# A change to a kernel

A Trainium2 kernel in raw Bass. Each change is traced through the code before it is run; then its result is given, and at the end why.

## The inputs

From the reference program:

~~~python
D_MODEL = 1024
BATCH = 1
SEQ = 512
DEPTH = 1
CHUNK = 64
D_RNN = 1024
RNN_BLOCKS = 16
RNN_BLOCK_DIM = D_RNN // RNN_BLOCKS
CONV_WIDTH = 4
LRU_C = 8.0
N_HEADS = 16
N_KV_HEADS = 4
HEAD_DIM = 64
D_ATTN = N_HEADS * HEAD_DIM
D_KV = N_KV_HEADS * HEAD_DIM
IDX_HEADS = 8
IDX_DIM = 64
TOPK_MAX = 256
D_FF = 4 * D_MODEL
N_BRANCHES = 2
EPS = 1e-6
SPLITS = (D_RNN, D_RNN, D_ATTN, D_KV, D_KV, IDX_HEADS * IDX_DIM, IDX_DIM, IDX_HEADS, N_BRANCHES * D_MODEL)
D_IN = D_RNN + D_RNN + D_ATTN + D_KV + D_KV + IDX_HEADS * IDX_DIM + IDX_DIM + IDX_HEADS + N_BRANCHES * D_MODEL
MEM_LEN = 256
GLA_HEADS = 4
GLA_DK = 64
GLA_DV = 128
GLA_RANK = 16
GLA_TAU = 16.0
GLA_CHUNK = 64
SWA_HEADS = 8
SWA_KV_HEADS = 2
SWA_DH = 64
WINDOW = 128
REL_BUCKETS = 32
REL_MAX_DIST = 128
CROSS_HEADS = 4
CROSS_DH = D_MODEL // CROSS_HEADS
D_FF_2 = 2816
CONV_WIDTH_2 = 3
GLA_KW = GLA_HEADS * GLA_DK
GLA_VW = GLA_HEADS * GLA_DV
SWA_QW = SWA_HEADS * SWA_DH
SWA_KVW = SWA_KV_HEADS * SWA_DH
def setup_inputs(seed=0):
    out = dict(first_inputs(seed))
    for name, value in second_inputs(seed + 1).items():
        if name != "x":
            out[name + "_2"] = value
    return out
def setup_inputs(seed=0):
    import zlib
    import numpy as np
    out = dict(_drawn_inputs(seed))
    spreads = {}
    factors = {'norm1_w': 3.591,
     'rg_ba': 8.0,
     'rg_bx': 8.0,
     'q_norm_w': 8.0,
     'k_norm_w': 8.0,
     'idx_k_norm_w': 6.307,
     'gate_b': 8.0,
     'norm2_w': 2.814,
     'norm_mix_2': 4.761,
     'b_alpha_2': 3.636,
     'gla_gain_2': 8.0,
     'sinks_2': 45.048,
     'norm_cross_2': 8.0,
     'norm_mem_2': 8.0,
     'norm_ffn_2': 15.76,
     'conv_b_2': 32.405,
     'norm_final_2': 8.076}
    for name, (base, spread) in spreads.items():
        noise = np.random.default_rng([zlib.crc32(name.encode()), seed]).standard_normal(out[name].shape)
        drawn = base * np.exp(spread * noise) if base else spread * noise
        out[name] = __import__('jax').numpy.asarray(drawn.astype(out[name].dtype))
    for name, factor in factors.items():
        out[name] = (out[name] * factor).astype(out[name].dtype)
    return out
~~~

## The kernel

This version passes the check below. Parts that the changes do not touch are left out, as marked.

~~~python
from contextlib import ExitStack
import numpy as np
import concourse.bass as bass
from concourse import mybir
F32 = mybir.dt.float32
F32R = mybir.dt.float32r
BF16 = mybir.dt.bfloat16
I32 = mybir.dt.int32
ALU = mybir.AluOpType
ACT = mybir.ActivationFunctionType
AX = mybir.AxisListType.X
ds = bass.ds
P = 128
T = 512
D = 1024
KT = D // P
QT = T // P
MEM = 256
EPS = 1e-6
SLOTS = 4
PIECES = 4
# ... lines 22 to 30 stand in the diff
J_OUT = 65
J_FF = 73
J_IN2 = 137
J_OUT2 = 156
# ... lines 35 to 43 left out
for _name, _n in (("norm1", 8), ("conv_w", 32), ("conv_b", 8), ("ba", 8), ("bx", 8), ("lam", 8), ("qn", 1),
                  ("kn", 1), ("ikn", 1), ("gate_b", 16), ("norm2", 8), ("mix", 8), ("b_alpha", 2), ("gla", 1),
# ... lines 46 to 49 left out
UNSEEN = -2.0e38
TAKEN = -3.0e38
TOP_K = 128
Y_ATT = 9
ATT_ORDER = (3, 2, 1, 0)
# ... lines 55 to 60 stand in the diff
    def did(self, ins):
        ins.then_inc(self.sem, 1)
        self.n += 1
    def wait(self):
        self.eng.wait_ge(self.sem, self.more + self.n)
    def enter(self, i, per):
        self.more = self.more + i * per
        return self.n
    def leave(self, began, count, per, more):
        assert self.n - began == per, (self.n - began, per)
        self.n, self.more = began + per * count, more
def heads_of_tile(t):
    return (t, 4 + t) if t < 4 else (4 + t, 8 + t)
def build(nc, w_all, x_t, mem_t, vecs, consts, rg_w, consts2, row_table, out):
    with ExitStack() as ctx:
        def sb(name, shape, dt=F32):
            return ctx.enter_context(nc.sbuf_tensor(name, shape, dt))
        def sem(name):
            return ctx.enter_context(nc.semaphore(name))
# ... lines 80 to 82 left out
        a_hi = sb("a_hi", [P, KT, T], F32R)
        a_lo = sb("a_lo", [P, KT, T], F32R)
        b_hi = sb("b_hi", [P, KT, T], F32R)
        b_lo = sb("b_lo", [P, KT, T], F32R)
        vec = sb("vec", [P, NVEC])
        cst = sb("cst", [P, 4 * P + 8])
        ident = cst[:, 0:P]
# ... lines 90 to 96 left out
        rq = sb("rq", [P, QT, 16])
        small = sb("small", [P, 144])
        sq = sb("sq", [P, 2, T])
# ... lines 100 to 102 left out
        arena = sb("arena", [P, 38, T])
        x = arena[:, 30:38, :]
        def tiles(i, n=1):
            return arena[:, i:i + n, :]
        def flat(ap):
            return ap.rearrange("p a b -> p (a b)")
        p1 = tiles(0, 17)
        score = tiles(17, 3)
        kz = tiles(20, 4)
        vz = tiles(24, 4).rearrange("p g (t c) -> p g t c", c=P)
        keep = flat(tiles(28, 2)).bitcast(BF16).rearrange("p (t c) -> p t c", c=T)
        ikz = tiles(30, 2)
        rel = tiles(32, 2)
        q_raw = tiles(9, 8)
# ... lines 117 to 123 stand in the diff
        act_t = tiles(0, 2)
        act_s = tiles(2, 2)
        PAD = 8
        rx = [flat(tiles(32, 2))[:, 0:PAD + T], flat(tiles(34, 2))[:, 0:PAD + T]]
        rg = [arena[:, 0, :], arena[:, 1, :]]
# ... lines 129 to 135 stand in the diff
        in2_tile = [12] + list(range(12)) + list(range(13, 19))
        c2 = flat(tiles(27, 2))
        w_alpha = c2[:, 0:256]
        rel_rows = c2[:, 256:384]
# ... lines 140 to 169 left out
        job_ps = [ctx.enter_context(nc.psum_tensor(f"job{i}", [P, T], F32)) for i in range(2)]
        s_ps = [ctx.enter_context(nc.psum_tensor(f"score{i}", [P, T], F32)) for i in range(3)]
        t_ps = [ctx.enter_context(nc.psum_tensor(f"turn{i}", [P, T], F32)) for i in range(2)]
        o_ps = ctx.enter_context(nc.psum_tensor("o", [P, T], F32))
        rnn_ps = ((s_ps[0], s_ps[1]), (s_ps[2], o_ps))
        def score_of(qt):
            c = (0, P, 0, 0)[qt]
            return (s_ps[2], s_ps[2], s_ps[1], s_ps[0])[qt][:, c:c + P * (qt + 1)]
# ... lines 178 to 184 left out
        def s(name):
            if name not in SEMS:
                SEMS[name] = sem(name)
            return SEMS[name]
        def vcol(name, i=0, n=1):
            if isinstance(i, int):
                return vec[:, VEC[name] + i:VEC[name] + i + n]
            return vec[:, ds(i + VEC[name], n)]
        def at(t, i):
            return t[:, i, :] if isinstance(i, int) else flat(t[:, ds(i, 1), :])
# ... lines 195 to 217 left out
        iw = small[:, 64:96].rearrange("p (t h) -> p t h", h=8)
        top8 = small[:, 96:120]
        nmax, rsum, rinv = small[:, 120:124], small[:, 124:128], small[:, 128:132]
# ... lines 221 to 229 left out
        def _(pe):
            mm, tp = nc.tensor.matmul, nc.tensor.transpose
            def block_of(k, kts, hi, lo, n=T, last=7, pieces=False):
                sl, ps = k % SLOTS, bank(k)
# ... lines 234 to 243 left out
            def open_job(k, m=0):
                if not early(k, m):
                    pe.wait_ge(s("lo_ready"), m * (4 * PIECES) + (k + 1) * PIECES)
                if not (isinstance(m, int) and k + 4 * m < 5):
                    pe.wait_ge(s("job_taken"), 4 * m + (k - 1) if k > 6 else 2)
            def job(k, hi, lo, m=0, n=T, last=7, tiles_ready=None):
                open_job(k, m)
                if tiles_ready is None:
                    block_of(k, range(last + 1), hi, lo, n, last, early(k, m)).then_inc(s("job_done"), 1)
                    return
                counts, base = tiles_ready
                for kt in range(last + 1):
                    pe.wait_ge(counts, base + kt + 1)
                    ins = block_of(k, [kt], hi, lo, n, last, early(k, m))
                ins.then_inc(s("job_done"), 1)
# ... lines 259 to 265 left out
            def spread(ps, col, tokens=QT, rows=slice(0, P)):
                for t in range(tokens):
                    ins = mm(ps[rows, t * P:t * P + P],
                             rcol[:, t, col:col + 1].to_broadcast([P, rows.stop - rows.start]),
                             ident, start=True, stop=True)
# ... lines 271 to 283 left out
            pe.wait_ge(s("qk_sq"), 1)
            sum_stat(sq[:, 0], 22, halves).then_inc(s("ik_sum"), 1)
# ... lines 286 to 291 left out
            spread(t_ps[0], 1).then_inc(s("qk_spread"), 1)
# ... lines 293 to 295 left out
            pe.wait_ge(s("job_taken"), 5)
            for n in range(24):
                t, h = 1 + n // 8, n % 8
                if n >= 3:
# ... lines 300 to 307 stand in the diff
            job(J_Q, a_hi, a_lo)
            pe.wait_ge(s("ik_normed"), 1)
            pe.wait_ge(s("iw_ready"), 1)
            pe.wait_ge(s("qk_inv"), 2)
            for c in range(2):
                spread(t_ps[c], 4 + 2 * c, rows=slice(0, 64))
                spread(t_ps[c], 5 + 2 * c, rows=slice(64, 128)).then_inc(s("qk_spread"), 1)
            for k in range(8):
                job(J_Q + k + 1, a_hi, a_lo)
                pe.wait_ge(s("qk_sq"), k + 4)
                for t in range(QT):
# ... lines 319 to 396 stand in the diff
                        job(k + c, hi, lo, m=i + m, n=n, last=last, tiles_ready=tiles_ready if c == 0 else None)
            jobs8(J_G1, a_hi, a_lo)
            jobs8(J_OA, b_hi, b_lo, tiles_ready=(s("ylo_ready"), 0))
            jobs8(J_OUT, a_hi, a_lo, tiles_ready=(s("mlo_ready"), 0))
            job(J_FF, b_hi, b_lo, tiles_ready=(s("xlo_ready"), 8))
            norm_sum(1)
            norm_job(2, J_FF + 1, b_hi, b_lo)
            for c in range(2, 8):
                job(J_FF + c, b_hi, b_lo)
# ... lines 406 to 479 left out
            for h in range(4):
                ps = (o_ps, s_ps[1])[h % 2]
# ... lines 482 to 581 left out
            def turn_values(c):
                pe.wait_ge(s("job_taken"), J_MEM + 8 + 2 * c + 2)
                pe.wait_ge(s("cr_pt"), 2 * min(c + 2, 4))
                for kk in range(2):
                    for e in range(2):
                        ins = tp(t_ps[0][:, (e * 2 + kk) * P:(e * 2 + kk + 1) * P],
                                 c_vt[:, 2 * c + kk, e * P:e * P + P], ident)
                ins.then_inc(s("cv_turned"), 1)
# ... lines 590 to 674 left out
        def _(act):
            fn = nc.scalar.activation
            def split(k, m=0):
                sl = k % SLOTS
                act.wait_ge(raw_landed[sl], 16 * m + 16 * (k // SLOTS + 1))
                if not (isinstance(m, int) and k + 4 * m < SLOTS):
                    act.wait_ge(s("job_done"), 4 * m + (k - 3))
                fn(w_hi[:, sl], raw[:, sl], ACT.Copy).then_inc(s("hi_ready"), 1)
# ... lines 683 to 696 left out
            def load_x():
                for c in range(4):
                    act.dma_start(x[:, 2 * c:2 * c + 2, :],
                                  x_t[2 * c:2 * c + 2].rearrange("k p t -> p k t")).then_inc(x_landed[c], 16)
# ... lines 701 to 723 left out
            act.wait_ge(s("job_taken"), 1)
            act.wait_ge(s("acc_done"), 8)
            fn(sq[:, 0, :], p1[:, 0, :], ACT.Square).then_inc(s("qk_sq"), 1)
            split(6)
            act.wait_ge(s("ik_sum"), 1)
            fn(rcol[:, :, 1], sums[:, :, 22], ACT.Sqrt, scale=1.0 / 64, bias=eps).then_inc(s("qk_root"), 1)
            act.wait_ge(s("iw_turned"), 1)
            fn(iw, t_ps[1][:].rearrange("p (t c) -> p t c", c=P)[:, :, 64:72], ACT.Copy,
               scale=float((64 ** -0.5) * (8 ** -0.5))).then_inc(s("iw_ready"), 1)
# ... lines 733 to 737 left out
            for n in range(24):
                t = 1 + n // 8
                act.wait_ge(s("idx_mm"), n + 1)
                if n >= 2:
                    act.wait_ge(s("idx_acc"), n - 1)
                fn(rel[:, n % 2, 0:P * (t + 1)], s_ps[n % 3][:, 0:P * (t + 1)], ACT.Relu).then_inc(s("idx_relu"), 1)
# ... lines 744 to 753 stand in the diff
                for c in range(4):
# ... lines 755 to 859 stand in the diff
            with act.Fori(0, 2) as i:
                for c in range(4):
                    split(J_G1 + 3 + c, i)
                    fn(at(b_hi, i * 4 + c), at(y_att, i * 4 + c), ACT.Copy).then_inc(s("yhi_ready"), 1)
                    act.wait_ge(s("job_taken"), i * 4 + (J_G1 + c + 1))
                    fn(at(sg1, i * 4 + c), at(sg1, i * 4 + c), ACT.Tanh, scale=0.5,
                       bias=scol(56, i * 4 + c)).then_inc(s("sg_ready"), 1)
            with act.Fori(0, 2) as i:
                for c in range(4):
                    split(J_OA + 3 + c, i)
                    act.wait_ge(s("mix_ready"), i * 4 + (c + 1))
                    fn(at(a_hi, i * 4 + c), at(mix, i * 4 + c), ACT.Copy, scale=0.5).then_inc(s("mhi_ready"), 1)
            for f in range(8):
                split(J_OUT + 3 + f)
                act.wait_ge(s("job_taken"), J_OUT + f + 1)
                prep(1, f, "norm2", b_hi)
            def ff_hidden(c, g, i):
                n = g * 8 + i * 4 + (c + 1)
                act.wait_ge(s("job_taken"), g * 16 + i * 4 + (J_FF + c + 1))
                fn(act_s[:, c % 2, :], act_t[:, c % 2, :], ACT.Square).then_inc(s("ff_sq"), 1)
                fn(at(a_hi, i * 4 + c), act_t[:, c % 2, :], ACT.Square).then_inc(s("fhi_ready"), 1)
# ... lines 881 to 1061 left out
            def take_turned(c):
                for e in range(2):
                    act.wait_ge(s("cr_turn"), 2 * c + e + 1)
                    fn(c_pt[c][e], t_ps[e][:], ACT.Copy).then_inc(s("cr_pt"), 1)
# ... lines 1066 to 1108 left out
            def ff2_pair(p, job0, i, f, m):
                for u in range(2):
                    act.wait_ge(s("job_taken"), i * 4 + (job0 + u + 1))
                    col = i * 2 + (22 * u + p)
                    fn(f_c[u], f_u[u][:, PAD:PAD + T], ACT.Identity, scale=vcol("conv_w2", col + 88),
                       bias=vcol("conv_b2", col)).then_inc(s("f_head"), 1)
# ... lines 1115 to 1118 left out
            k, done = J_FF2, 0
            for gi, g in enumerate(FF2_GROUPS):
# ... lines 1121 to 1134 left out
                k, done = k + 2 * g, done + g
# ... lines 1136 to 1153 left out
        def _(dve):
            v = nc.vector
            st = Steps(dve, s("dve_step"))
            did, settle = st.did, st.wait
            def stt(out_, a, sc, b, op0=ALU.mult, op1=ALU.mult):
                return v.scalar_tensor_tensor(out=out_, in0=a, scalar=sc, in1=b, op0=op0, op1=op1)
            def tt(out_, a, b, op):
                return v.tensor_tensor(out_, a, b, op)
            def ts(out_, a, s1, s2=None, op0=ALU.mult, op1=ALU.bypass):
                if s2 is None:
                    return v.tensor_scalar(out_, a, s1, None, op0)
                return v.tensor_scalar(out_, a, s1, s2, op0, op1)
            def done(k, m=0):
                dve.wait_ge(s("job_done"), 4 * m + (k + 1))
            def take(k, dst, m=0, w=T, by=None):
                done(k, m)
                tt(dst, bank(k)[:, 0:w], rstd[:] if by is None else by, ALU.mult).then_inc(s("job_taken"), 1)
# ... lines 1171 to 1174 left out
            def add_square(n, f):
                dve.wait_ge(s("sq_ready"), 8 * n + f + 1)
                if f == 0:
                    v.tensor_copy(acc[:], sq[:, 0, :]).then_inc(s("acc_done"), 1)
                else:
                    dve.wait_ge(s("acc_done"), 8 * n + f)
                    tt(acc[:], acc[:], sq[:, f % 2, :], ALU.add).then_inc(s("acc_done"), 1)
# ... lines 1182 to 1184 left out
            def lo_part(n, f, name, hi, lo):
                dve.wait_ge(s("xhi_ready"), 8 * n + f + 1)
                stt(lo[:, f, :], x[:, f, :], vcol(name, f), hi[:, f, :].bitcast(F32), ALU.mult,
                    ALU.subtract).then_inc(s("xlo_ready"), 1)
# ... lines 1189 to 1195 left out
            did(ts(small[:, 8:16], vcol("lam", 0, 8), -1.0, 0.0, ALU.mult, ALU.max))
            dve.wait_ge(s("lam_step"), 3)
            settle()
            did(tt(small[:, 8:16], small[:, 8:16], small[:, 0:8], ALU.add))
# ... lines 1200 to 1205 stand in the diff
            did(tt(kqn, vcol("kn"), vcol("qn"), ALU.mult))
            v.memset(kz, 0.0).then_inc(s("kv_zeroed"), 1)
            v.memset(vz, 0.0).then_inc(s("kv_zeroed"), 1)
            did(v.memset(ikz, 0.0))
            norm_inverse(1)
            take(J_IK, p1[:, 0, :])
            take(J_IQ, p1[:, 1, :])
            take(J_IQ + 1, p1[:, 2, :])
            dve.wait_ge(s("qk_root"), 1)
            v.reciprocal(rcol[:, :, 1], rcol[:, :, 1]).then_inc(s("qk_inv"), 1)
            take(J_IQ + 2, p1[:, 3, :])
            dve.wait_ge(s("qk_spread"), 1)
            dve.wait_ge(s("job_taken"), 1)
            settle()
            stt(ikz[0:64, 0, :], p1[0:64, 0, :], vcol("ikn")[0:64], t_ps[0][0:64, :]).then_inc(s("ik_normed"), 1)
# ... lines 1221 to 1223 left out
            for n in range(24):
# ... lines 1225 to 1227 left out
                if h == 0:
                    ts(score[:, t - 1, 0:w], rel[:, n % 2, 0:w], iw[:, t, h:h + 1]).then_inc(s("idx_acc"), 1)
                else:
                    dve.wait_ge(s("idx_acc"), n)
                    stt(score[:, t - 1, 0:w], rel[:, n % 2, 0:w], iw[:, t, h:h + 1], score[:, t - 1, 0:w],
                        ALU.mult, ALU.add).then_inc(s("idx_acc"), 1)
            dve.wait_ge(s("idx_acc"), 24)
# ... lines 1235 to 1246 stand in the diff
                    for t in range(3):
                        did(v.max(top8[:, 8 * t:8 * t + 8], score[:, t, 0:P * (t + 2)]))
                    settle()
                    for t in range(3):
# ... lines 1251 to 1257 stand in the diff
                    did(stt(kz[0:64, 2 * c, :], p1[0:64, J_K + c, :], kqn[0:64], t_ps[c][0:64, :]))
                    stt(kz[64:128, 2 * c + 1, :], p1[64:128, J_K + c, :], kqn[64:128],
                        t_ps[c][64:128, :]).then_inc(s("k_normed"), 1)
            settle()
            did(v.memset(keep[:, 0, 0:64], 0.0))
            did(v.tensor_copy(keep[:, 0, 64:P], masked))
            for t in (1, 2, 3):
                w = P * (t + 1)
                did(ts(keep[:, t, 0:w], score[:, t - 1, 0:w], (UNSEEN + TAKEN) / 2, MASKED, ALU.is_gt, ALU.mult))
            dve.wait_ge(s("qk_root"), 3)
# ... lines 1268 to 1364 stand in the diff
                    dve.wait_ge(s("yhi_ready"), i * 4 + (c + 1))
                    tt(at(b_lo, i * 4 + c), at(y_att, i * 4 + c), at(b_hi, i * 4 + c).bitcast(F32),
                       ALU.subtract).then_inc(s("ylo_ready"), 1)
            with dve.Fori(0, 2) as i:
                began = st.enter(i, 0)
                for c in range(4):
                    n = i * 4 + (c + 1)
                    f = i * 4 + c
                    done(J_OA + c, i)
                    dve.wait_ge(s("sg_ready"), n)
                    stt(at(sg1, f), at(sg1, f), 1.0, job_ps[(J_OA + c) % 2][:], ALU.add, ALU.mult).then_inc(
                        s("job_taken"), 1)
                    dve.wait_ge(s("job_taken"), i * 4 + (J_OA + c + 1))
                    tt(at(mix, f), at(mix, f), at(sg1, f), ALU.add).then_inc(s("mix_ready"), 1)
                    dve.wait_ge(s("mhi_ready"), n)
                    stt(at(a_lo, f), at(mix, f), 0.5, at(a_hi, f).bitcast(F32), ALU.mult,
                        ALU.subtract).then_inc(s("mlo_ready"), 1)
                st.leave(began, 2, 0, 0)
            def add_to_x(k, f):
                done(k)
                tt(x[:, f, :], x[:, f, :], job_ps[k % 2][:], ALU.add).then_inc(s("job_taken"), 1)
# ... lines 1386 to 1647 left out
            for gi, g in enumerate(FF2_GROUPS):
# ... lines 1649 to 1651 left out
                first = 1 if gi == 0 else 0
                with dve.Fori(first, g // 2) as i:
                    began = st.enter(i - first if first else i, 4)
# ... lines 1655 to 1670 left out
            for f in range(8):
                stt(o_out[:, f, :], x[:, f, :], vcol("final", f), rstd[:]).then_inc(s("out_ready"), 1)
def pack(w, cols=None):
    k, c = w.shape
    if c % P:
        w = np.concatenate([w, np.zeros((k, P - c % P), w.dtype)], axis=1)
    return w.reshape(k // P, P, -1, P).transpose(2, 1, 0, 3).reshape(-1, P, k)
def columns(a):
    return a.reshape(-1, P).T
def interleave(a, b):
    return np.stack([a, b], axis=1).reshape((-1,) + a.shape[1:])
def layout(i):
    f32 = np.float32
    w = i["w_in"][0]
    cuts = np.cumsum((1024, 1024, 1024, 256, 256, 512, 64, 8))
    rx, rg, q, k, v, iq, ik, iw, g = np.split(w, cuts, axis=1)
    heads = [h for t in range(8) for h in heads_of_tile(t)]
    q = q.reshape(D, 16, 64)[:, heads].reshape(D, D)
# ... lines 1689 to 1696 stand in the diff
    w2 = i["w_in_2"][0]
    gq, gk, gv, gr, ga, sq, sk, sv = np.split(w2, np.cumsum((256, 256, 512, 512, 16, 512, 128)), axis=1)
    swa = [t + 4 * half for t in range(4) for half in range(2)]
    sq = sq.reshape(D, 8, 64)[:, swa].reshape(D, 512)
    wo2 = i["w_out_2"][0]
    wo2 = np.concatenate([wo2[:512], wo2[512:].reshape(8, 64, D)[swa].reshape(512, D)], axis=0)
    jobs += [pack(a) for a in (ga, gq, gk, gv, gr, sq, sk, sv, wo2, i["w_q_c_2"][0], i["w_k_c_2"][0],
                               i["w_v_c_2"][0], i["w_o_c_2"][0])]
    up = pack(i["w_up_2"][0])
# ... lines 1706 to 1726 left out
    rg_w = np.zeros((8, P, 2 * P), f32)
# ... lines 1728 to 1732 left out
    first = (p < 64) + 0 * np.arange(64)
# ... lines 1734 to 1766 left out
~~~

## The check

Each version is built for the chip and then run in the instruction-level simulator with its race detector on. The run must end, and the outputs must be finite and agree with the reference within bounds. A version can fail by a data race, a semaphore race, a deadlock, NaN or inf, wrong values, a read of memory that it has not written, or a refusal by the build. The simulator fills memory that was never written with NaN and refuses most reads of bytes that still belong to an earlier tile.

## Change 1, to the kernel above

~~~diff
--- before.py
+++ after.py
@@ -22,9 +22,9 @@
 J_IK = 0
 J_IQ = 1
 J_K = 5
-J_V = 7
-J_Q = 9
-J_RNN = 17
+J_Q = 7
+J_RNN = 15
+J_V = 31
 J_MIX = 33
 J_G1 = 49
 J_OA = 57
@@ -55,6 +55,7 @@
 MASKED = -1.0e30
 GELU_A = 0.7978845608028654
 GELU_B = 0.044715
+GELU_ROOT = (GELU_A * GELU_B) ** 0.5
 class Steps:
     def __init__(self, eng, sem):
         self.eng, self.sem, self.n, self.more = eng, sem, 0, 0
@@ -117,7 +118,7 @@
         y_att = tiles(Y_ATT, 8)
         prob = tiles(30, 4)
         prob_t = tiles(34, 4)
-        q_now = tiles(17, 2)
+        v_raw = tiles(34, 2)
         mix = tiles(0, 8)
         gate = arena[:, 19, :]
         sg1 = tiles(20, 8)
@@ -129,7 +130,7 @@
         rc = [arena[:, 2, :], arena[:, 3, :]]
         rr = [arena[:, 4, :], arena[:, 5, :]]
         ri = [arena[:, 6, :], arena[:, 7, :]]
-        ra = [arena[:, 36, :], arena[:, 37, :]]
+        ra = [arena[:, 17, :], arena[:, 18, :]]
         rt = [arena[:, 8, :], arena[:, 19, :]]
         rgw = tiles(30, 2)[:, :, 0:2 * P]
         in2 = tiles(0, 19)
@@ -300,8 +301,6 @@
                     pe.wait_ge(s("idx_relu"), n - 2)
                 mm(s_ps[n % 3][:, 0:P * (t + 1)], p1[:, J_IQ + h // 2, t * P:t * P + P],
                    ikz[:, h % 2, 0:P * (t + 1)], start=True, stop=True).then_inc(s("idx_mm"), 1)
-            job(J_V, a_hi, a_lo)
-            job(J_V + 1, a_hi, a_lo)
             for c in range(2):
                 pe.wait_ge(s("qk_sq"), c + 2)
                 sum_stat(sq[:, 1 - c], 16 + 2 * c, halves).then_inc(s("qk_sum"), 1)
@@ -319,78 +318,70 @@
                     ins = mm(sums[:, t, 2 * k:2 * k + 2], sq[:, (k + 1) % 2, t * P:t * P + P], halves,
                              start=True, stop=True)
                 ins.then_inc(s("qk_sum"), 1)
-            turn_v = [t_ps[0], t_ps[1]]
-            pe.wait_ge(s("k_normed"), 2)
-            for c in range(2):
-                for t in range(QT):
-                    ins = tp(turn_v[c][:, t * P:t * P + P], p1[:, J_V + c, t * P:t * P + P], ident)
-                ins.then_inc(s("v_turned"), 1)
             job(J_RNN + 1, a_hi, a_lo)
             pe.wait_ge(s("qk_root"), 3)
-            def rnn_gates(u, i):
-                pe.wait_ge(s("conv_done"), i * 2 + (u + 1))
-                pe.wait_ge(s("rgw_landed"), (i + 1) * 16)
+            def rnn_gates(f):
+                u = f % 2
+                pe.wait_ge(s("conv_done"), f + 1)
+                pe.wait_ge(s("rgw_landed"), (f // 2 + 1) * 16)
                 for c in range(2):
                     ins = mm(rnn_ps[u][c][:], rgw[:, u, c * P:c * P + P], rc[u], start=True, stop=True)
                 ins.then_inc(s("rnn_mm"), 1)
-            def rnn_body(i, ahead):
-                job(J_RNN + 2, a_hi, a_lo, m=i)
-                job(J_RNN + 3, a_hi, a_lo, m=i)
-                rnn_gates(0, i)
-                if ahead:
-                    job(J_RNN + 4, a_hi, a_lo, m=i)
-                    rnn_gates(1, i)
-                    job(J_RNN + 5, a_hi, a_lo, m=i)
-            with pe.Fori(0, 3) as i:
-                rnn_body(i, True)
-            rnn_body(3, False)
-            rnn_gates(1, 3)
-            def head(kvt, i, hh):
-                u, half = hh // 2, hh % 2
-                n, m0 = kvt * 8 + hh, i * 4
-                k, m = J_MIX + n, i
+            for i in range(4):
+                k = J_RNN + 4 * i
+                job(k + 2, a_hi, a_lo)
+                job(k + 3, a_hi, a_lo)
+                rnn_gates(2 * i)
+                job(k + 4, a_hi, a_lo)
+                rnn_gates(2 * i + 1)
+                job(k + 5, a_hi, a_lo)
+            def turn_values():
+                for c in range(2):
+                    pe.wait_ge(s("job_taken"), J_V + c + 1)
+                    for t in range(QT):
+                        ins = tp(t_ps[c][:, t * P:t * P + P], v_raw[:, c, t * P:t * P + P], ident)
+                    ins.then_inc(s("v_turned"), 1)
+            def head(j):
+                f, half, kvt = j // 2, j % 2, j // 8
+                k = J_MIX + j
                 hi, lo = (a_hi, a_lo) if half == 0 else (b_hi, b_lo)
-                def scores(qt, ps):
-                    w = P * (qt + 1)
-                    mm(ps, q_now[:, u, qt * P:qt * P + P], kz[:, 2 * kvt + half, 0:w],
+                for qt in ATT_ORDER:
+                    mm(score_of(qt), q_raw[:, f, qt * P:qt * P + P], kz[:, 2 * kvt + half, 0:P * (qt + 1)],
                        start=True, stop=True).then_inc(s("att_mm"), 1)
-                if half == 0:
-                    pe.wait_ge(s("q_copied"), i * 2 + (kvt * 4 + u + 1))
-                for qt in ATT_ORDER:
-                    scores(qt, score_of(qt))
-                if hh == 1:
-                    pe.wait_ge(s("rlo_ready"), 8)
-                open_job(k, m)
+                if j == 0:
+                    turn_values()
+                open_job(k)
                 block_of(k, range(0, 4), hi, lo)
-                pe.wait_ge(s("att_prob"), m0 * 4 + (4 * n + 1))
+                if j == 0:
+                    pe.wait_ge(s("vz_ready"), 2)
+                pe.wait_ge(s("att_prob"), 4 * j + 1)
                 for kt in range(4):
                     ins = tp(t_ps[0][:, kt * P:kt * P + P], prob[:, 3, kt * P:kt * P + P], ident)
                 ins.then_inc(s("att_turn"), 1)
-                pe.wait_ge(s("att_prob"), m0 * 4 + (4 * n + 2))
+                pe.wait_ge(s("att_prob"), 4 * j + 2)
                 for kt in range(3):
                     ins = tp(s_ps[1][:, kt * P:kt * P + P], prob[:, 2, kt * P:kt * P + P], ident)
                 ins.then_inc(s("att_turn"), 1)
+                if j == 1:
+                    pe.wait_ge(s("rlo_ready"), 8)
                 block_of(k, range(4, 6), hi, lo)
-                pe.wait_ge(s("att_prob"), m0 * 4 + (4 * n + 4))
+                pe.wait_ge(s("att_prob"), 4 * j + 4)
                 for kt in range(2):
                     tp(t_ps[1][:, P + kt * P:2 * P + kt * P], prob[:, 1, kt * P:kt * P + P], ident)
                 tp(t_ps[1][:, 0:P], prob[:, 0, 0:P], ident).then_inc(s("att_turn"), 1)
                 block_of(k, range(6, 8), hi, lo).then_inc(s("job_done"), 1)
-                pe.wait_ge(s("turn_act"), m0 * 2 + (2 * n + 2))
-                pe.wait_ge(s("turn_dve"), m0 + (n + 1))
-                if half == 0:
-                    pe.wait_ge(s("att_out"), i * 2 + (kvt * 4 + u + 1))
+                pe.wait_ge(s("turn_act"), 2 * j + 2)
+                pe.wait_ge(s("turn_dve"), j + 1)
+                if half == 0 and f >= 1:
+                    pe.wait_ge(s("att_out"), f)
                 for kt in range(4):
                     ins = mm(o_ps[:, kt * P:T], vz[:, 2 * kvt + half, kt, :], prob_t[:, kt, kt * P:T],
                              start=half == 0 and kt == 0, stop=half == 1 and kt == 3, skip_group_check=True)
                 ins.then_inc(s("att_pv"), 1)
-            pe.sem_inc(s("att_pv"), 1)
             pe.wait_ge(s("rnn_tanh"), 8)
             pe.wait_ge(s("k_normed"), 2)
-            for kvt in range(2):
-                with pe.Fori(0, 2) as i:
-                    for hh in range(4):
-                        head(kvt, i, hh)
+            for j in range(16):
+                head(j)
             def jobs8(k, hi, lo, m=0, tiles_ready=None, n=T, last=7):
                 with pe.Fori(0, 2) as i:
                     for c in range(4):
@@ -744,10 +735,8 @@
                 if n == 12:
                     act.wait_ge(s("job_taken"), J_K + 1)
                     fn(sq[:, 1, :], p1[:, J_K, :], ACT.Square).then_inc(s("qk_sq"), 1)
-            split(10)
             act.wait_ge(s("job_taken"), J_K + 2)
             fn(sq[:, 0, :], p1[:, J_K + 1, :], ACT.Square).then_inc(s("qk_sq"), 1)
-            split(11)
             act.wait_ge(s("qk_sum"), 2)
             fn(rcol[:, :, 4:8], sums[:, :, 16:20], ACT.Sqrt, scale=1.0 / 64, bias=eps).then_inc(s("qk_root"), 1)
             with act.Fori(0, 2) as i:
@@ -755,105 +744,107 @@
                     split(J_Q + 3 + c, i)
                     act.wait_ge(s("job_taken"), i * 4 + (J_Q + c + 1))
                     act.wait_ge(s("qk_sum"), i * 4 + (c + 1))
-                    fn(sq[:, (c + 1) % 2, :], at(p1, i * 4 + (J_Q + c)), ACT.Square).then_inc(s("qk_sq"), 1)
-            act.wait_ge(s("kv_zeroed"), 2)
-            for c in range(2):
-                act.wait_ge(s("v_turned"), c + 1)
-                v4 = t_ps[c][:].rearrange("p (t c) -> p t c", c=P)
-                fn(vz[:, 2 * c, :, 0:64], v4[:, :, 0:64], ACT.Copy)
-                fn(vz[:, 2 * c + 1, :, 64:128], v4[:, :, 64:128], ACT.Copy).then_inc(s("vz_ready"), 1)
+                    fn(sq[:, (c + 1) % 2, :], at(q_raw, i * 4 + c), ACT.Square).then_inc(s("qk_sq"), 1)
             act.wait_ge(s("qk_sum"), 10)
             fn(rq[:], sums[:, :, 0:16], ACT.Sqrt, bias=eps64).then_inc(s("qk_root"), 1)
             split(J_RNN + 3)
             split(J_RNN + 4)
-            def conv_head(u, i):
-                act.wait_ge(s("job_taken"), i * 4 + (J_RNN + 2 * u + 1))
-                f = i * 2 + u
+            def scol(c0, f):
+                return small[:, c0 + f:c0 + f + 1] if isinstance(f, int) else small[:, ds(f + c0, 1)]
+            def conv_head(f):
+                u = f % 2
+                act.wait_ge(s("job_taken"), J_RNN + 2 * f + 1)
+                if f >= 2:
+                    act.wait_ge(s("rnn_m"), f - 1)
                 fn(rc[u], rx[u][:, PAD:PAD + T], ACT.Identity, scale=vcol("conv_w", f + 24),
                    bias=vcol("conv_b", f)).then_inc(s("conv_head"), 1)
-            def gelu_square(u, i):
-                act.wait_ge(s("job_taken"), i * 4 + (J_RNN + 2 * u + 2))
-                fn(sq[:, u, :], rg[u], ACT.Square).then_inc(s("gelu_sq"), 1)
-            def rnn_decay(u, i):
-                f, n = i * 2 + u, i * 2 + (u + 1)
-                act.wait_ge(s("rnn_mm"), n)
-                fn(rr[u], rnn_ps[u][0][:], ACT.Tanh, scale=0.5, bias=half_ba_at(f)).then_inc(s("act_step"), 1)
-                fn(ri[u], rnn_ps[u][1][:], ACT.Tanh, scale=0.5, bias=half_bx_at(f)).then_inc(s("rnn_tanh"), 1)
-                act.wait_ge(s("rnn_tanh"), n)
-                fn(ra[u], rr[u], ACT.Exp, scale=half_lam_at(f), bias=half_lam_at(f)).then_inc(s("act_step"), 1)
-                fn(rr[u], rr[u], ACT.Tanh, scale=neg_half_lam_at(f), bias=neg_half_lam_at(f)).then_inc(
-                    s("rnn_a"), 1)
-            def scol(c0, f):
-                return small[:, ds(f + c0, 1)]
-            def half_lam_at(f):
-                return scol(16, f)
-            def neg_half_lam_at(f):
-                return scol(24, f)
-            def half_ba_at(f):
-                return scol(32, f)
-            def half_bx_at(f):
-                return scol(40, f)
-            def rnn_pair(i, ahead):
-                act.dma_start(rgw, rg_w[ds(i * 2, 2)].rearrange("f p c -> p f c")).then_inc(
-                    s("rgw_landed"), 16)
-                conv_head(0, i)
-                gelu_square(0, i)
-                split(J_RNN + 5, i)
-                conv_head(1, i)
-                split(J_RNN + 6, i)
-                gelu_square(1, i)
-                rnn_decay(0, i)
-                if ahead:
-                    split(J_RNN + 7, i)
-                rnn_decay(1, i)
-                for u in range(2):
-                    act.wait_ge(s("gelu_p"), i * 2 + (u + 1))
-                    fn(sq[:, u, :], sq[:, u, :], ACT.Tanh).then_inc(s("gelu_tanh"), 1)
-                if ahead:
-                    split(J_RNN + 8, i)
-                for u in range(2):
-                    act.wait_ge(s("rnn_m"), i * 2 + (u + 1))
-                    fn(rt[u], rt[u], ACT.Sqrt, scale=0.25).then_inc(s("rnn_root"), 1)
-                for u in range(2):
-                    act.wait_ge(s("rnn_y"), i * 2 + (u + 1))
-                    fn(at(b_hi, i * 2 + u), rt[u], ACT.Copy).then_inc(s("rhi_ready"), 1)
-            def q_copy(tile):
-                for u in range(2):
-                    fn(q_now[:, u, :], at(q_raw, tile + u), ACT.Copy).then_inc(s("q_copied"), 1)
-            with act.Fori(0, 3) as i:
-                rnn_pair(i, True)
-            q_copy(0)
-            rnn_pair(3, False)
-            act.sem_inc(s("att_out"), 1)
-            def two_pairs(kvt, i):
-                for hh in range(4):
-                    n, half, f = kvt * 8 + hh, hh % 2, i * 2 + (kvt * 4 + hh // 2)
-                    split(J_MIX + n + 3, i)
-                    for e, qt in enumerate(ATT_ORDER):
-                        w = P * (qt + 1)
-                        act.wait_ge(s("att_max"), i * 16 + (4 * n + e + 1))
-                        fn(prob[:, qt, 0:w], prob[:, qt, 0:w], ACT.Exp, bias=nmax[:, qt:qt + 1], scale=-1.0,
-                           accum_out=rsum[:, qt:qt + 1]).then_inc(s("att_exp"), 1)
-                    for e, qt in enumerate((3, 2)):
-                        act.wait_ge(s("att_turn"), i * 12 + (3 * n + e + 1))
-                        if e == 0:
-                            act.wait_ge(s("att_pv"), i * 4 + (n + 1))
-                        fn(prob_t[:, 0:qt + 1, qt * P:qt * P + P],
-                           (t_ps[0], s_ps[1])[e][:, 0:P * (qt + 1)].rearrange("p (k c) -> p k c", c=P),
-                           ACT.Copy).then_inc(s("turn_act"), 1)
-                    if half == 0:
-                        act.wait_ge(s("job_taken"), i * 4 + (J_MIX + n + 1))
-                        act.wait_ge(s("params_ready"), 1)
-                        fn(gate, gate, ACT.Tanh, scale=0.5, bias=scol(48, f)).then_inc(s("gate_ready"), 1)
-                    else:
-                        act.wait_ge(s("att_pv"), i * 4 + (n + 2))
-                        fn(at(arena, f + Y_ATT), o_ps[:], ACT.Copy).then_inc(s("att_out"), 1)
-            with act.Fori(0, 2) as i:
-                two_pairs(0, i)
-                q_copy(i * 2 + 2)
-            two_pairs(1, 0)
-            q_copy(6)
-            two_pairs(1, 1)
+            def gelu_square(f):
+                act.wait_ge(s("job_taken"), J_RNN + 2 * f + 2)
+                fn(sq[:, f % 2, :], rg[f % 2], ACT.Square, scale=GELU_ROOT).then_inc(s("gelu_sq"), 1)
+            def gelu_tanh(f):
+                act.wait_ge(s("gelu_p"), f + 1)
+                fn(sq[:, f % 2, :], sq[:, f % 2, :], ACT.Tanh).then_inc(s("gelu_tanh"), 1)
+            def rnn_decay(f):
+                u = f % 2
+                act.wait_ge(s("rnn_mm"), f + 1)
+                if f >= 2:
+                    act.wait_ge(s("rlo_ready"), f - 1)
+                fn(rr[u], rnn_ps[u][0][:], ACT.Tanh, scale=0.5, bias=scol(32, f)).then_inc(s("act_step"), 1)
+                fn(ri[u], rnn_ps[u][1][:], ACT.Tanh, scale=0.5, bias=scol(40, f)).then_inc(s("rnn_tanh"), 1)
+                act.wait_ge(s("rnn_tanh"), f + 1)
+                fn(ra[u], rr[u], ACT.Exp, scale=scol(16, f), bias=scol(16, f)).then_inc(s("act_step"), 1)
+                fn(rt[u], rr[u], ACT.Exp, scale=scol(8, f), bias=scol(8, f)).then_inc(s("act_step"), 1)
+                fn(rr[u], rr[u], ACT.Tanh, scale=scol(24, f), bias=scol(24, f)).then_inc(s("rnn_a"), 1)
+            def rnn_root(f):
+                act.wait_ge(s("rnn_m"), f + 1)
+                fn(rt[f % 2], rt[f % 2], ACT.Sqrt, scale=0.25).then_inc(s("rnn_root"), 1)
+            def rnn_high(f):
+                act.wait_ge(s("rnn_y"), f + 1)
+                fn(b_hi[:, f, :], rt[f % 2], ACT.Copy).then_inc(s("rhi_ready"), 1)
+            conv_head(0)
+            for i in range(4):
+                k, f = J_RNN + 4 * i, 2 * i
+                act.dma_start(rgw, rg_w[f:f + 2].rearrange("f p c -> p f c")).then_inc(s("rgw_landed"), 16)
+                gelu_square(f)
+                split(k + 5)
+                conv_head(f + 1)
+                split(k + 6)
+                gelu_square(f + 1)
+                rnn_decay(f)
+                gelu_tanh(f)
+                split(k + 7)
+                rnn_decay(f + 1)
+                gelu_tanh(f + 1)
+                split(k + 8)
+                if i < 3:
+                    conv_head(f + 2)
+                rnn_root(f)
+                rnn_root(f + 1)
+                if i < 3:
+                    rnn_high(f)
+                    rnn_high(f + 1)
+            def values():
+                for c in range(2):
+                    act.wait_ge(s("v_turned"), c + 1)
+                    v4 = t_ps[c][:].rearrange("p (t c) -> p t c", c=P)
+                    fn(vz[:, 2 * c, :, 0:64], v4[:, :, 0:64], ACT.Copy)
+                    fn(vz[:, 2 * c + 1, :, 64:128], v4[:, :, 64:128], ACT.Copy).then_inc(s("vz_ready"), 1)
+            def exponentials(j):
+                for e, qt in enumerate(ATT_ORDER):
+                    w = P * (qt + 1)
+                    act.wait_ge(s("att_max"), 4 * j + e + 1)
+                    fn(prob[:, qt, 0:w], prob[:, qt, 0:w], ACT.Exp, bias=nmax[:, qt:qt + 1], scale=-1.0,
+                       accum_out=rsum[:, qt:qt + 1]).then_inc(s("att_exp"), 1)
+            def take_turned(j):
+                for e, qt in enumerate((3, 2)):
+                    act.wait_ge(s("att_turn"), 3 * j + e + 1)
+                    if e == 0 and j >= 1:
+                        act.wait_ge(s("att_pv"), j)
+                    fn(prob_t[:, 0:qt + 1, qt * P:qt * P + P],
+                       (t_ps[0], s_ps[1])[e][:, 0:P * (qt + 1)].rearrange("p (k c) -> p k c", c=P),
+                       ACT.Copy).then_inc(s("turn_act"), 1)
+            act.wait_ge(s("kv_zeroed"), 2)
+            act.wait_ge(s("params_ready"), 1)
+            for j in range(16):
+                f, half = j // 2, j % 2
+                split(J_MIX + j + 3)
+                if j == 0:
+                    values()
+                exponentials(j)
+                if j == 0:
+                    rnn_high(6)
+                take_turned(j)
+                if j == 0:
+                    rnn_high(7)
+                if half == 0:
+                    act.wait_ge(s("job_taken"), J_MIX + j + 1)
+                    fn(gate, gate, ACT.Tanh, scale=0.5, bias=scol(48, f)).then_inc(s("gate_ready"), 1)
+                else:
+                    act.wait_ge(s("att_pv"), j + 1)
+                    fn(y_att[:, f, :], o_ps[:], ACT.Copy).then_inc(s("att_out"), 1)
+            act.wait_ge(s("att_pv"), 16)
+            act.wait_ge(s("att_out"), 8)
+            load_x()
             act.wait_ge(s("att_pv"), 17)
             act.wait_ge(s("att_out"), 9)
             load_x()
@@ -1200,6 +1191,8 @@
             settle()
             did(ts(half_lam, small[:, 8:16], -4.0))
             did(ts(neg_half_lam, small[:, 8:16], 4.0))
+            settle()
+            did(ts(small[:, 8:16], small[:, 8:16], -8.0))
             did(ts(half_ba, vcol("ba", 0, 8), 0.5))
             did(ts(half_bx, vcol("bx", 0, 8), 0.5))
             ts(half_gb, vcol("gate_b", 0, 16), 0.5).then_inc(s("params_ready"), 1)
@@ -1235,12 +1228,10 @@
             for t in (1, 2, 3):
                 w = P * (t + 1)
                 did(tt(score[:, t - 1, w - 64:w], score[:, t - 1, w - 64:w], unseen, ALU.add))
-            for k in (J_V, J_V + 1):
-                take(k, p1[:, k, :])
             dve.wait_ge(s("qk_root"), 2)
             v.reciprocal(rcol[:, :, 4:8], rcol[:, :, 4:8]).then_inc(s("qk_inv"), 1)
             dve.wait_ge(s("kv_zeroed"), 2)
-            take(J_Q, p1[:, J_Q, :])
+            take(J_Q, q_raw[:, 0, :])
             for c in range(8):
                 for _ in range(TOP_K // 8 // 8):
                     settle()
@@ -1251,7 +1242,7 @@
                         did(v.match_replace(score[:, t, 0:P * (t + 2)], top8[:, 8 * t:8 * t + 8],
                                             score[:, t, 0:P * (t + 2)], TAKEN))
                 if c < 7:
-                    take(J_Q + c + 1, p1[:, J_Q + c + 1, :])
+                    take(J_Q + c + 1, q_raw[:, c + 1, :])
                 if c < 2:
                     dve.wait_ge(s("qk_spread"), c + 2)
                     settle()
@@ -1268,97 +1259,108 @@
             did(v.reciprocal(rq[:], rq[:]))
             settle()
             did(ts(rq[:], rq[:], -1.0))
-            def conv_tail(u, i):
+            def conv_tail(f):
+                u = f % 2
                 for j in range(3):
-                    dve.wait_ge(s("conv_head"), i * 2 + (u + 1)) if j == 0 else settle()
-                    ins = stt(rc[u], rx[u][:, PAD - 3 + j:PAD - 3 + j + T], vcol("conv_w", i * 2 + (u + 8 * j)),
+                    dve.wait_ge(s("conv_head"), f + 1) if j == 0 else settle()
+                    ins = stt(rc[u], rx[u][:, PAD - 3 + j:PAD - 3 + j + T], vcol("conv_w", f + 8 * j),
                               rc[u], ALU.mult, ALU.add)
                     if j < 2:
                         did(ins)
                 ins.then_inc(s("conv_done"), 1)
-            def rnn_pair(i, ahead):
-                dve.wait_ge(s("job_taken"), i * 4 + (J_RNN + 1))
-                conv_tail(0, i)
-                take(J_RNN + 2, rx[1][:, PAD:PAD + T], m=i)
-                take(J_RNN + 3, rg[1], m=i)
-                dve.wait_ge(s("job_taken"), i * 4 + (J_RNN + 4))
-                conv_tail(1, i)
-                for u in range(2):
-                    n = i * 2 + (u + 1)
-                    dve.wait_ge(s("gelu_sq"), n)
-                    did(ts(sq[:, u, :], sq[:, u, :], GELU_A * GELU_B, GELU_A, ALU.mult, ALU.add))
+            def gelu_inner(f):
+                u = f % 2
+                dve.wait_ge(s("gelu_sq"), f + 1)
+                stt(sq[:, u, :], sq[:, u, :], GELU_A, rg[u], ALU.add, ALU.mult).then_inc(s("gelu_p"), 1)
+            def rnn_input(f):
+                u = f % 2
+                dve.wait_ge(s("rnn_a"), f + 1)
+                dve.wait_ge(s("conv_done"), f + 1)
+                did(stt(ri[u], ri[u], 1.0, rc[u], ALU.add, ALU.mult))
+                stt(rt[u], rt[u], 1.0, rr[u], ALU.add, ALU.mult).then_inc(s("rnn_m"), 1)
+                dve.wait_ge(s("gelu_tanh"), f + 1)
+                did(stt(sq[:, u, :], sq[:, u, :], 1.0, rg[u], ALU.add, ALU.mult))
+            def rnn_scan(f):
+                u = f % 2
+                dve.wait_ge(s("rnn_root"), f + 1)
+                settle()
+                did(tt(ri[u], ri[u], rt[u], ALU.mult))
+                settle()
+                did(v.tensor_tensor_scan(rr[u], ra[u], ri[u], 0.0, ALU.mult, ALU.add))
+                settle()
+                stt(rt[u], sq[:, u, :], 0.5, rr[u]).then_inc(s("rnn_y"), 1)
+            def rnn_low(f):
+                dve.wait_ge(s("rhi_ready"), f + 1)
+                dve.wait_ge(s("rnn_y"), f + 1)
+                tt(b_lo[:, f, :], rt[f % 2], b_hi[:, f, :].bitcast(F32), ALU.subtract).then_inc(s("rlo_ready"), 1)
+            def att_scores(j):
+                for e, qt in enumerate(ATT_ORDER):
+                    w = P * (qt + 1)
+                    dve.wait_ge(s("att_mm"), 4 * j + (4 if e == 2 else e + 1))
+                    v.tensor_tensor_reduce(prob[:, qt, 0:w], score_of(qt), keep[:, qt, 0:w], rq[:, qt, j:j + 1],
+                                           3.0e38, ALU.add, ALU.min, nmax[:, qt:qt + 1]).then_inc(s("att_max"), 1)
+            def att_probabilities(j):
+                for e, qt in enumerate(ATT_ORDER):
+                    w = P * (qt + 1)
+                    dve.wait_ge(s("att_exp"), 4 * j + e + 1)
+                    did(v.reciprocal(rinv[:, qt:qt + 1], rsum[:, qt:qt + 1]))
                     settle()
-                    tt(sq[:, u, :], sq[:, u, :], rg[u], ALU.mult).then_inc(s("gelu_p"), 1)
-                if ahead:
-                    take(J_RNN + 4, rx[0][:, PAD:PAD + T], m=i)
-                for u in range(2):
-                    n = i * 2 + (u + 1)
-                    dve.wait_ge(s("rnn_a"), n)
-                    did(tt(rt[u], ra[u], ra[u], ALU.mult))
-                    settle()
-                    stt(rt[u], rt[u], 1.0, rr[u], ALU.add, ALU.mult).then_inc(s("rnn_m"), 1)
-                    dve.wait_ge(s("conv_done"), n)
-                    did(stt(ri[u], ri[u], 1.0, rc[u], ALU.add, ALU.mult))
-                    dve.wait_ge(s("gelu_tanh"), n)
-                    did(stt(sq[:, u, :], sq[:, u, :], 1.0, rg[u], ALU.add, ALU.mult))
-                if ahead:
-                    take(J_RNN + 5, rg[0], m=i)
-                settle()
-                for u in range(2):
-                    n = i * 2 + (u + 1)
-                    dve.wait_ge(s("rnn_root"), n)
-                    did(tt(ri[u], ri[u], rt[u], ALU.mult))
-                    settle()
-                    did(v.tensor_tensor_scan(rr[u], ra[u], ri[u], 0.0, ALU.mult, ALU.add))
-                    settle()
-                    stt(rt[u], sq[:, u, :], 0.5, rr[u]).then_inc(s("rnn_y"), 1)
-                for u in range(2):
-                    n = i * 2 + (u + 1)
-                    dve.wait_ge(s("rhi_ready"), n)
-                    dve.wait_ge(s("rnn_y"), n)
-                    tt(at(b_lo, i * 2 + u), rt[u], at(b_hi, i * 2 + u).bitcast(F32), ALU.subtract).then_inc(
-                        s("rlo_ready"), 1)
+                    ts(prob[:, qt, 0:w], prob[:, qt, 0:w], rinv[:, qt:qt + 1]).then_inc(s("att_prob"), 1)
+            def att_turned(j):
+                dve.wait_ge(s("att_turn"), 3 * j + 3)
+                if j >= 1:
+                    dve.wait_ge(s("att_pv"), j)
+                did(v.tensor_copy(prob_t[:, 0, 0:P], t_ps[1][:, 0:P]))
+                v.tensor_copy(prob_t[:, 0:2, P:2 * P], t_ps[1][:, P:3 * P].rearrange(
+                    "p (k c) -> p k c", c=P)).then_inc(s("turn_dve"), 1)
+            def att_gate(j):
+                f, k = j // 2, J_MIX + j
+                if j % 2 == 0:
+                    take(k, gate)
+                else:
+                    done(k)
+                    dve.wait_ge(s("gate_ready"), f + 1)
+                    stt(mix[:, f, :], gate, 1.0, job_ps[k % 2][:], ALU.add, ALU.mult).then_inc(s("job_taken"), 1)
             for u in range(2):
                 did(v.memset(rx[u][:, 0:PAD], 0.0))
             settle()
             take(J_RNN, rx[0][:, PAD:PAD + T])
             take(J_RNN + 1, rg[0])
-            with dve.Fori(0, 3) as i:
-                began = st.enter(i, 16)
-                rnn_pair(i, True)
-                st.leave(began, 3, 16, 0)
-            rnn_pair(3, False)
-            def attend(kvt, i, hh):
-                n, half, f = kvt * 8 + hh, hh % 2, i * 2 + (kvt * 4 + hh // 2)
-                first = i * 16 + 4 * n
-                for e, qt in enumerate(ATT_ORDER):
-                    w = P * (qt + 1)
-                    dve.wait_ge(s("att_mm"), first + (4 if e == 2 else e + 1))
-                    v.tensor_tensor_reduce(prob[:, qt, 0:w], score_of(qt), keep[:, qt, 0:w], rq[:, qt, i * 4 + n:i * 4 + n + 1],
-                                           3.0e38, ALU.add, ALU.min, nmax[:, qt:qt + 1]).then_inc(s("att_max"), 1)
-                for e, qt in enumerate(ATT_ORDER):
-                    w = P * (qt + 1)
-                    dve.wait_ge(s("att_exp"), first + e + 1)
-                    did(v.reciprocal(rinv[:, qt:qt + 1], rsum[:, qt:qt + 1]))
-                    settle()
-                    ts(prob[:, qt, 0:w], prob[:, qt, 0:w], rinv[:, qt:qt + 1]).then_inc(s("att_prob"), 1)
-                dve.wait_ge(s("att_turn"), i * 12 + (3 * n + 3))
-                dve.wait_ge(s("att_pv"), i * 4 + (n + 1))
-                did(v.tensor_copy(prob_t[:, 0, 0:P], t_ps[1][:, 0:P]))
-                v.tensor_copy(prob_t[:, 0:2, P:2 * P], t_ps[1][:, P:3 * P].rearrange(
-                    "p (k c) -> p k c", c=P)).then_inc(s("turn_dve"), 1)
-                if half == 0:
-                    take(J_MIX + n, gate, m=i)
-                else:
-                    done(J_MIX + n, i)
-                    dve.wait_ge(s("gate_ready"), i * 2 + (kvt * 4 + hh // 2 + 1))
-                    stt(at(mix, f), gate, 1.0, job_ps[(J_MIX + n) % 2][:], ALU.add,
-                        ALU.mult).then_inc(s("job_taken"), 1)
+            conv_tail(0)
+            for i in range(4):
+                k, f = J_RNN + 4 * i, 2 * i
+                take(k + 2, rx[1][:, PAD:PAD + T])
+                take(k + 3, rg[1])
+                conv_tail(f + 1)
+                gelu_inner(f)
+                gelu_inner(f + 1)
+                dve.wait_ge(s("conv_done"), f + 2)
+                take(k + 4, rx[0][:, PAD:PAD + T] if i < 3 else v_raw[:, 0, :])
+                rnn_input(f)
+                rnn_input(f + 1)
+                settle()
+                take(k + 5, rg[0] if i < 3 else v_raw[:, 1, :])
+                if i < 3:
+                    conv_tail(f + 2)
+                    rnn_scan(f)
+                    rnn_scan(f + 1)
+                    rnn_low(f)
+                    rnn_low(f + 1)
             settle()
-            for kvt in range(2):
-                for i in range(2):
-                    for hh in range(4):
-                        attend(kvt, i, hh)
+            att_scores(0)
+            rnn_scan(6)
+            att_probabilities(0)
+            att_turned(0)
+            rnn_scan(7)
+            rnn_low(6)
+            rnn_low(7)
+            dve.wait_ge(s("rlo_ready"), 8)
+            att_gate(0)
+            for j in range(1, 16):
+                att_scores(j)
+                att_probabilities(j)
+                att_turned(j)
+                att_gate(j)
             with dve.Fori(0, 2) as i:
                 for c in range(4):
                     take(J_G1 + c, at(sg1, i * 4 + c), m=i)
@@ -1689,8 +1691,8 @@
     w_oa = i["w_o_attn"][0].reshape(16, 64, D)[heads].reshape(D, D)
     ff_in = pack(i["w_ff_in"][0])
     ff_out = i["w_ff_out"][0]
-    jobs = [pack(np.concatenate([ik, iw], axis=1)), pack(iq), pack(k), pack(v), pack(q),
-            interleave(pack(rx), pack(rg)), interleave(pack(g[:, :D]), pack(i["w_o_rnn"][0])), pack(g[:, D:]),
+    jobs = [pack(np.concatenate([ik, iw], axis=1)), pack(iq), pack(k), pack(q),
+            interleave(pack(rx), pack(rg)), pack(v), interleave(pack(g[:, :D]), pack(i["w_o_rnn"][0])), pack(g[:, D:]),
             pack(w_oa), pack(i["w_out"][0])]
     for n in range(4):
         jobs += [ff_in[8 * n:8 * n + 8], pack(ff_out[D * n:D * n + D])]
~~~

### Trace

1. The hunks in the diff's order.
   - Job constants: Q becomes 7..14, RNN 15..30, V 31..32. `J_MIX` stays 33.
   - `GELU_ROOT` is added. `q_now` goes, and `v_raw` = tiles 34..35.
   - `ra` moves from tiles 36, 37 to 17, 18.
   - PE: the V jobs, the transposes of V, the RNN loop and the heads are unrolled and reordered. `pe.sem_inc(s("att_pv"), 1)` is removed.
   - ACT: `split(10)` and `split(11)` go. The RNN, value and attention code is rewritten. `act.sem_inc(s("att_out"), 1)` is removed. A group of waits on 16 and 8 plus `load_x()` is added before the existing group on 17 and 9.
   - DVE: `small[:, 8:16]` is scaled by -8. Takes go to `q_raw` and `v_raw`. The RNN and attention are rewritten.
   - Host `layout`: V is packed after RNN.

2. Job numbering. `pack(k)` gives two jobs (5, 6), Q eight (7..14), the interleaved RNN sixteen (15..30), V two (31, 32). In the PE loop at i=3, k=27, so `job(k + 4)` is 31 and `job(k + 5)` is 32, which are the V jobs. DVE takes them into `v_raw[:, 0, :]` and `v_raw[:, 1, :]`. The host order agrees.

3. Splits on ACT. The Q loop emits `J_Q + 3 + c` over two trips, 10..17, which covers the removed 10 and 11. Then come 18 and 19. The RNN loop emits k+5..k+8, which is 20..23 at i=0, 28..31 at i=2 and 32..35 at i=3. Attention emits `J_MIX + j + 3`, 36..51. No gap and no repeat.

4. Do the new tiles collide? `ra` (17, 18) overlays `score`. ACT writes it after `rnn_mm`, whose matmuls wait on `conv_done`, and `conv_tail(0)` stands on DVE after the `keep` instructions and a `settle()`. `v_raw[:, 0]` overlays `rx[1]`. The last readers of `rx[1]` are `conv_head(7)`, which `conv_tail(7)` waits for, and `conv_tail(7)` itself; DVE executes `dve.wait_ge(s("conv_done"), f + 2)` with 8 before the take. `prob_t` overlays `v_raw`, and its first write waits for `att_turn`, which follows the V transposes on PE; TensorE matmuls complete in program order by the Trainium skill's TensorE page.

5. RNN trips. At i=0, DVE's `take(k + 2)` and `take(k + 3)` bring `job_taken` to 18 and 19. `conv_head(1)` asks for 15+2+1=18 and `gelu_square(1)` for 19. `conv_head(2)` asks for 20, reached by `take(k + 4)`. Its overwrite of `rc[0]` waits `rnn_m` >= 1, and DVE's multiply that reads `rc[0]` precedes that increment in its FIFO. `rnn_decay(2)` waits `rlo_ready` >= 1, which covers `rr[0]` and `rt[0]`. At i=3 `rnn_low` is deferred: 6 and 7 come after the first head's turn. No cycle appears among DVE, ACT and PE here.

6. Does the new decay use the right factor? `half_lam` is -4 times the softplus and `small[:, 8:16]` becomes -8 times it, after a `settle()` behind its two readers. `rt` = exp(-8s(1+tanh)) equals the square of `ra`, replacing `tt(rt, ra, ra)`. The square with `GELU_ROOT` gives A·B·x², plus A, times x: the same inner value.

7. Head j=0. PE issues four scores, then `turn_values()` waits `job_taken` >= 33; DVE's take of job 32 makes it 33. ACT's `split(36)` needs `job_done` >= 33, met by job 32. `values()` drains `t_ps` and increments `vz_ready` to 2, which PE awaits before reusing `t_ps[0]`. DVE's `rnn_scan(6)` and `rnn_scan(7)` need `rnn_root` 7 and 8, which ACT issued before. `rnn_high(7)` waits `rnn_y` 8, issued by DVE after `att_turned(0)`, whose `att_turn` 3 comes from PE after `att_prob` 4, with no wait that needs `rnn_high(7)`. It progresses.

8. Head j=1 reads `b_hi`, `b_lo` tiles 0..3 before `pe.wait_ge(s("rlo_ready"), 8)`. Are those tiles ordered? PE has waited `conv_done` 8 in `rnn_gates(7)`, and `conv_tail(7)` runs on DVE after `rnn_low(5)`, with waits on `dve_step` between. Tiles 0..3 are covered, and 4..7 follow the explicit wait.

9. `gate` is arena tile 19, also `rt[1]`. `att_gate(0)` comes after `dve.wait_ge(s("rlo_ready"), 8)`, so both readers of `rt[1]` are finished. `y_att` overlays `q_raw`: tile f is copied out after `att_pv` >= 2f+2, past both heads that read it.

10. Totals of the attention semaphores. `att_pv` is raised by `ins.then_inc(s("att_pv"), 1)` once per head, 16 heads, total 16. Formerly `pe.sem_inc` added one, giving 17. `att_out` is raised once per odd head, 8 in all; formerly `act.sem_inc` made it 9. Inside the heads the waits were rebased: `att_pv` j instead of n+1, `att_out` f instead of f+1. Those agree with the lower base.

11. After the loop ACT runs `act.wait_ge(s("att_pv"), 16)`, `act.wait_ge(s("att_out"), 8)` and `load_x()`. All three can proceed. Next come the unchanged context lines:
    `act.wait_ge(s("att_pv"), 17)`
    `act.wait_ge(s("att_out"), 9)`
    `load_x()`
    Who supplies the 17th increment? Both extra increments are deleted, and the printed code shows only the sixteen. Could a later PE instruction in left-out lines supply it?

12. PE after head 15 enters `jobs8(J_G1, ...)`. ACT's last split before the wait is 15+36=51, so weights exist for jobs 49, 50 and 51. Job 52 needs `split(J_G1 + 3 + c, i)` with c=0, which stands after the wait of 17 on ACT. PE therefore stops in `jobs8(J_G1)` at job 52, before any later code. DVE then stops in its G1 loop; moreover ACT issues no further `yhi_ready` or `sg_ready`. A left-out later increment of `att_pv` on PE is unreachable, and `att_out` likewise comes from ACT itself, which is blocked. The wait can never be met.

13. The second `load_x()` would write `x` twice and raise `x_landed` again, but it is not reached. The first one overlays `prob` and `prob_t` (tiles 30..37), whose readers are past once `att_pv` is 16.

14. Weighing: steps 2 to 9 found no earlier race, missing write or illegal operand. The leftover wait for `att_pv` 17 against a total of 16 is certain on every schedule. The forecast is a hang, with ACT held at that wait, PE at job 52 and DVE behind them.

Verdict before the run: it deadlocks (chance of passing: 2 in 100).

### Result

The version deadlocked.

~~~text
DeadlockException: Deadlock detected!
simulate(): machine quiescent with 9 timeline(s) still parked — deadlock:
  The program has branches, so an instruction said to be still to come may never run.
  Core 0: ACT is stuck at I-7078 (EventSemaphore, just before kernel.py:690): att_pv (Sem143) is 16 and must be >= 17. Everything found on this core that adds to it has run; PE I-2032 (Matmult, kernel.py:378) is the last in program order.
  Core 0: SP is stuck at I-11887 (FusedRegOps, just before kernel.py:206): lo_ready (Sem108) is 208 and must be >= 212. PL I-118 (TensorTensor, kernel.py:215) adds 1 on each pass of its loop, and PL is stuck in that loop at I-118; 15 more instructions would add to it.
  Core 0: DVE is stuck at I-11981 (FusedRegOps, just before kernel.py:1152): yhi_ready (Sem215) is 0 and must be >= 1. ACT I-7111 (Activation, kernel.py:854) would add 1, but comes 11 instructions after I-7078, where ACT is stuck; 3 more instructions would add to it.
  Core 0: PL is stuck at I-118 (TensorTensor, kernel.py:215): hi_ready (Sem109) is 52 and must be >= 53. ACT I-7098 (Activation, kernel.py:673) would add 1, but comes 9 instructions after I-7078, where ACT is stuck; 135 more instructions would add to it.
  Core 0: PE is stuck at I-2136 (RegisterAlu, just before kernel.py:239): lo_ready (Sem108)
~~~

## Trying a fix

Steps 10 to 12 found this: ACT's line has `att_pv` at 16 against 17, at the old wait group. The DVE line (`yhi_ready` 0) and PL line (`hi_ready` 52) trace back to it; PE's line is cut. One group and one `load_x()` must remain, counting 16 and 8.

~~~diff
--- before.py
+++ after.py
@@ -845,7 +845,4 @@
             act.wait_ge(s("att_pv"), 16)
             act.wait_ge(s("att_out"), 8)
-            load_x()
-            act.wait_ge(s("att_pv"), 17)
-            act.wait_ge(s("att_out"), 9)
             load_x()
             with act.Fori(0, 2) as i:
~~~

The remaining waits equal the sixteen `att_pv` and eight `att_out` increments, so ACT reaches the G1 splits that PL and PE need. `x` is loaded once after the last reads of `prob` and `prob_t`, and `x_landed` keeps its old totals. The risk is a fault beyond attention that the hang hid, such as wrong values from the reordered jobs or a dependence in left-out lines; the traced arithmetic and orders make that unlikely. Chance of passing: 90 in 100.

The patched version passed the check.

The pass confirms that waits on 16 and 8 with one `load_x()` are met and that no second fault lay behind the hang in the simulator; the patched version was not run on a chip. The patch cures the fault: the totals waited for are the ones the heads produce. It adds no order, gives up no overlap and no part of the change, and the printed code shows no other wait to mend.

## Why change 1 failed

A wait for at least a count can be met only if the increments that can run before it reach that count. Before the change, the bare `pe.sem_inc(s("att_pv"), 1)` and `act.sem_inc(s("att_out"), 1)` made up the difference of one. A chip would hang too (not run): the Trainium skill's page on debugging hangs lists unsatisfiable semaphore waits as a cause.

The trace in hindsight. The forecast of a hang was right. Steps 10 to 12 decided it, and they hold. Step 8 closes on `conv_done` 8, with "waits on `dve_step` between". A more direct close is in `rnn_decay`: `act.wait_ge(s("rlo_ready"), f - 1)` asks for 6 at f = 7, before the eighth `rnn_tanh` that PE awaits ahead of the heads. Step 11's question about left-out increments is settled by the message: all adders found had run. Step 13's second load never ran; the patched version has one load after attention. Its pass bears out the outcome of steps 2 to 9 in the simulator only.

To carry over. When a rewrite deletes bare `sem_inc` offsets and rebases waits, recount each such semaphore's final total and compare it with every remaining wait, including unchanged lines just after the edited block.
